# A change to a kernel

A Trainium2 kernel in Tile. Each change is traced through the code before it is run; then its result is given, and at the end why.

## The inputs

From the reference program:

~~~python
D_MODEL = 1024
BATCH = 1
SEQ = 256
DEPTH = 1
EPS = 1e-6
CONV_WIDTH = D_MODEL
CONV_K = 3
GDN_HEADS = 8
GDN_DK = 128
GDN_DV = 128
GDN_CONV_K = 4
GDN_CHUNK = 64
GDN_QK = GDN_HEADS * GDN_DK
GDN_VW = GDN_HEADS * GDN_DV
D_FF = 256 * ((8 * D_MODEL // 3 + 255) // 256)
FFN_CONV_K = 3
IN_SPLITS = (CONV_WIDTH, CONV_WIDTH, CONV_WIDTH, GDN_QK, GDN_QK, GDN_VW, GDN_VW, GDN_HEADS, GDN_HEADS, D_MODEL, D_MODEL)
IN_WIDTH = sum(IN_SPLITS)
N_HEADS_A = 8
HEAD_DIM_A = 64
ROPE_DIM_A = HEAD_DIM_A // 4
NOPE_DIM_A = HEAD_DIM_A - ROPE_DIM_A
KV_RANK = 128
IDX_HEADS = 8
IDX_DIM = 32
IDX_ROPE_DIM = IDX_DIM // 4
TOPK_MAX = 256
N_HEADS_B = 8
HEAD_DIM_B = 64
WIDTH_A = N_HEADS_A * HEAD_DIM_A
WIDTH_B = N_HEADS_B * HEAD_DIM_B
MIX_WIDTH = WIDTH_A + WIDTH_B
Q_BLOCK = 128
ROPE_THETA = 500000.0
PEER_HEADS = 8
N_KEYS = 128
N_EXPERTS = N_KEYS * N_KEYS
PEER_KEY_DIM = 128
PEER_TOPK = 16
PEER_CHUNK = 128
IN_COLS = sum(IN_SIZES)
_drawn_inputs = setup_inputs
def setup_inputs(seed=0):
    out = dict(first_inputs(seed))
    for name, value in second_inputs(seed + 1).items():
        if name != "x":
            out[name + "_2"] = value
    return out
def setup_inputs(seed=0):
    import zlib
    import numpy as np
    out = dict(_drawn_inputs(seed))
    spreads = {}
    factors = {'gdn_norm_g': 5.913,
     'norm_ffn_g': 3.335,
     'g_mix_2': 2.732,
     'g_kv_2': 7.882,
     'g_out_a_2': 8.0,
     'g_out_b_2': 8.0,
     'g_ffn_2': 5.813}
    for name, (base, spread) in spreads.items():
        noise = np.random.default_rng([zlib.crc32(name.encode()), seed]).standard_normal(out[name].shape)
        drawn = base * np.exp(spread * noise) if base else spread * noise
        out[name] = jnp.asarray(drawn.astype(out[name].dtype))
    for name, factor in factors.items():
        out[name] = (out[name] * factor).astype(out[name].dtype)
    return out
~~~

## The kernel

This version passes the check below. Parts that the changes do not touch are left out, as marked.

~~~python
import math
from contextlib import ExitStack
import concourse.bass as bass
import concourse.tile as tile
from concourse import mybir
from concourse._compat import with_exitstack
F32 = mybir.dt.float32
F32R = mybir.dt.float32r
F16 = mybir.dt.float16
I32 = mybir.dt.int32
U32 = mybir.dt.uint32
AF = mybir.ActivationFunctionType
OP = mybir.AluOpType
AX = mybir.AxisListType
PSUM = bass.MemoryType.PSUM
P = 128
S = 256
D = 1024
KT = 8
EPS = 1e-6
# ... lines 21 to 30 left out
CC = {"ident": (0, 128), "iota": (128, 128), "tri": (256, 128), "lvl": (384, 384), "cneg": (768, 512),
      "eye16": (1280, 256)}
class Stream:
    def __init__(self, nc, pool, entries, la, sa, raw_bufs, part_bufs):
        self.nc, self.pool, self.e = nc, pool, entries
        self.la, self.sa = la, sa
        self.raw_bufs, self.part_bufs = raw_bufs, part_bufs
        self.raws, self.parts = {}, {}
        self.il = self.isp = self.ig = 0
        self.due, self.owed = [], []
        self.hook = None
        self.late = False
        self.limit = self.hold = len(entries)
# ... lines 44 to 54 left out
        t = self.pool.tile([P, 1024], F32, tag="raw", name=f"raw{self.il}", bufs=self.raw_bufs)
# ... lines 56 to 76 left out
    def low(self):
        while self.owed and self.owed[0][0] <= self.hold:
            self.nc.vector.tensor_sub(*self.owed.pop(0)[1])
    def fill(self):
        if self.owed:
            i, aps = self.owed.pop(0)
            n = aps[0].shape[-1]
            if n > 512:
                self.owed.insert(0, (i, [x[:, n // 2:] for x in aps]))
                aps = [x[:, :n // 2] for x in aps]
            self.nc.vector.tensor_sub(*aps)
    def get(self):
        self.low()
        self.pump()
        i = self.ig
        if i == 0 or not self.late:
            self.low()
        self.ig += 1
        self.run(i)
        self.mid()
        return self.parts.pop(i)
# ... lines 98 to 100 left out
    def later(self, n, fn, *args):
        self.due.append((self.ig + n - 1, fn, args))
    def run(self, upto):
        while True:
# ... lines 105 to 108 left out
            for _, fn, args in k:
                fn(*args)
    def flush(self):
        while self.due:
            self.run(min(d[0] for d in self.due))
class Background:
    def __init__(self, steps=1):
        self.now, self.steps, self.gens = 0, steps, []
    def add(self, gen, wait=0):
        self.gens.append([self.now + wait, gen])
    def step(self):
        i = min(range(len(self.gens)), key=lambda k: self.gens[k][0])
# ... lines 121 to 127 stand in the diff
            if self.gens and min(g[0] for g in self.gens) <= self.now:
                self.step()
    def drain(self):
# ... lines 131 to 139 stand in the diff
            nc.gpsimd.dma_start(dump[name], t)
    perm = ctx.enter_context(tc.tile_pool(name="perm", bufs=1, reuse_waits="tile"))
    wpool = ctx.enter_context(tc.tile_pool(name="wpool", bufs=1, reuse_waits="tile"))
# ... lines 143 to 147 left out
    def add(name, j, n=1024):
        ent.append((a[name][j], n))
# ... lines 150 to 173 left out
    W = Stream(nc, wpool, ent, la=5, sa=2, raw_bufs=3, part_bufs=4)
# ... lines 175 to 191 left out
    ident, iota = (cst[:, CC[k][0]:CC[k][0] + 128] for k in ("ident", "iota"))
# ... lines 193 to 211 left out
        nc.vector.tensor_scalar(m, src, scale, eps, op0=OP.mult, op1=OP.add)
# ... lines 213 to 216 left out
    class Mean:
        def __init__(self, pool, name, eps=EPS):
            self.parts = pool.tile([P, 3], F32, name=name)
            self.eps, self.name = eps, name
# ... lines 221 to 228 left out
        def last(self):
# ... lines 230 to 245 left out
        nc.tensor.matmul(o, lh, rl, start=False, stop=False)
# ... lines 247 to 250 left out
        for kt in range(KT):
# ... lines 252 to 255 left out
    def gemm_a2(act, outs):
        parts = [W.get(), W.get()]
        ah, al = act
        for q in range(4):
            if q:
                W.mid()
            for o, (hi, lo) in zip(outs, parts):
                for kt in (2 * q, 2 * q + 1):
                    c = slice(kt * P, (kt + 1) * P)
                    mm3(o, hi[:, c], lo[:, c], ah[:, kt, :], al[:, kt, :], kt == 0, kt == KT - 1)
    def gemm_b(act, outs, k0, first, last, n=512):
        hi, lo = W.get()
        ah, al = act
        for kk in range(2):
            for t in range(2):
# ... lines 271 to 274 left out
                mm3(outs[t], ah[:, k0 + kk, ts], al[:, k0 + kk, ts], hi[:, c], lo[:, c],
                    first and kk == 0, (last[t] if isinstance(last, tuple) else last) and kk == 1)
    def gemm_p(n, passes, done=None):
        W.limit = W.ig + 4
        if n > 2:
            W.hold = W.ig + 2
        parts = [W.get() for _ in range(n)]
        for p, products in enumerate(passes):
            for i, (hi, lo) in enumerate(parts):
                if p or i:
                    W.mid()
                for o, (ah, al), c, first, last in products(i):
                    mm3(o, ah, al, hi[:, c], lo[:, c], first, last)
# ... lines 288 to 290 left out
            if done:
                done(p)
        W.limit = W.hold = len(W.e)
    def rows2(act, o, k0, t, first, last, n=512, c0=0):
        ts, c1 = slice(t * P, (t + 1) * P), c0 + o.shape[-1]
        return [(o, [a_[:, k0 + kk, ts] for a_ in act], slice(kk * n + c0, kk * n + c1), first and kk == 0, last and kk == 1)
                for kk in range(2)]
    def scaled(pool, x, r, name):
        xn = pool.tile([P, D], F32, name=name, tag="xn", bufs=2)
        for q in range(2):
            c, d = slice(q * 256, (q + 1) * 256), slice(512 + q * 256, 768 + q * 256)
            nc.vector.tensor_scalar(xn[:, c], x[:, c], r, None, op0=OP.mult)
# ... lines 303 to 309 stand in the diff
                nc.tensor.transpose(pts[q][:, kk, t * P:(t + 1) * P], xn[t][:, kt * P:(kt + 1) * P], ident)
        for q, pt in enumerate(pts):
            ks = slice(2 * q, 2 * q + 2)
            if B is None:
                for kk in range(2):
                    kt = 2 * q + kk
                    nc.scalar.activation(hh[:, kt], pt[:, kk], AF.Copy, scale=A[:, kt:kt + 1])
                for kk in range(2):
                    kt = 2 * q + kk
                    nc.vector.scalar_tensor_tensor(hl[:, kt], pt[:, kk], A[:, kt:kt + 1], hh[:, kt].bitcast(F32),
                                                   op0=OP.mult, op1=OP.subtract)
            else:
                f = pool.tile([P, 2, S], F32, tag="fmtmp", bufs=2, name=f"{name}f{q}")
                for kk in range(2):
                    kt = 2 * q + kk
                    if q % 2:
                        nc.scalar.activation(f[:, kk], pt[:, kk], AF.Identity, scale=A[:, kt:kt + 1], bias=B[:, kt:kt + 1])
                    else:
                        nc.vector.tensor_scalar(f[:, kk], pt[:, kk], A[:, kt:kt + 1], B[:, kt:kt + 1], op0=OP.mult, op1=OP.add)
                split_from(hh[:, ks], hl[:, ks], f)
            if after:
                after(q)
    def ada(chunks, bufs, acc, bank, pace, lag):
        todo = [(n, kt) for n in chunks for kt in range(8)]
        def load(i):
            if i < len(todo):
                n, kt = todo[i]
                nc.sync.dma_start(bufs[i % len(bufs)], a["w_ada"][n, kt])
# ... lines 338 to 340 left out
        for i, (n, kt) in enumerate(todo):
            src = bufs[i % len(bufs)]
            if kt == 0:
                nc.vector.tensor_scalar(acc, src, cact[:, 0:1], None, op0=OP.mult)
            else:
                nc.vector.scalar_tensor_tensor(acc, src, cact[:, kt:kt + 1], acc, op0=OP.mult, op1=OP.add)
            if kt == 7 and n in (2, 5):
                nc.sync.dma_start(src[0:1], a["b_ada"][:, n * D:(n + 1) * D])
# ... lines 349 to 355 stand in the diff
                for q in range(2):
                    c = slice(q * 512, (q + 1) * 512)
                    pg = yield from bank(None)
# ... lines 359 to 361 left out
                    yield from bank(pg)
# ... lines 363 to 365 left out
            else:
                k = (0, 1, None, 2, 3)[n]
                m = mods[:, k * 8:k * 8 + 8]
                pm = yield from bank(None)
# ... lines 370 to 373 left out
                yield from bank(pm)
                if k % 2:
                    nc.vector.scalar_tensor_tensor(m, m, 1.0, pc("gmix2" if k == 1 else "gffn2"), op0=OP.add, op1=OP.mult)
    with ExitStack() as b1:
        with ExitStack() as s1:
            ps = s1.enter_context(tc.tile_pool(name="psA", bufs=1, reuse_waits="tile", space=PSUM))
            warm = ps.tile([P, P], F32, tag="g", bufs=4, name="warm")
            for _ in range(WARM):
                nc.tensor.matmul(warm, ones, ones, start=True, stop=True)
            with tc.tile_pool(name="n1", bufs=1, reuse_waits="tile") as n1:
                jk = [n1.tile([P, D], F32, name=f"jk{t}") for t in range(2)]
                ss = n1.tile([P, 2], F32, name="ss")
                nc.scalar.activation(jk[0], xt[0], AF.Square, accum_out=ss[:, 0:1])
                nc.vector.scalar_tensor_tensor(jk[1], xt[1], 1.0, xt[1], op0=OP.mult, op1=OP.mult, accum_out=ss[:, 1:2])
# ... lines 388 to 390 left out
                xn = [scaled(n1, xt[t], r[:, t:t + 1], f"h{t}") for t in range(2)]
                W.low()
                norm_fm(xn, n1, ps, "g", 4, pc("gmix1"), None, "h", lambda q: W.start(1 + q // 2) if q % 2 else None, True)
# ... lines 394 to 399 left out
            gq = sg_.enter_context(tc.tile_pool(name="gq", bufs=1, reuse_waits="tile"))
# ... lines 401 to 452 left out
            sol, done = {}, {"qk": 0, "L": 0, "v": 0, "S": 0}
            room = [2]
            bg = Background(2)
            def bank(nm, n=4):
                assert room[0] >= 0
                return ps.tile([P, n, P], F32, tag="s", bufs=4, name=nm)
# ... lines 459 to 568 left out
            def norms():
# ... lines 570 to 575 left out
                bk = gq.tile([P, 2, 8], F32, name="bk")
# ... lines 577 to 617 left out
            def gdn(g):
                hs = (2 * g, 2 * g + 1)
                sy = [(c, h) for c in range(2) for h in hs]
                L, AT, X = Ls[:, 4 * g:4 * g + 4], ATs[g], Xs[:, 4 * g:4 * g + 4]
                dk0 = sol["dk0"]
                def sb(nm, tag):
# ... lines 624 to 640 left out
                for l in range(3):
# ... lines 642 to 671 left out
                    if l == 1:
                        while done["v"] < 2 * g + 2 or "bk" not in sol:
                            yield 1
                        bk, rq, nbe, qe = (sol[n] for n in ("bk", "rq", "nbe", "qe"))
# ... lines 676 to 763 left out
            def share(tile):
# ... lines 765 to 770 left out
                return ps.tile([P, 512], F32, tag="s", bufs=4, name=f"pada{W.ig}")
# ... lines 772 to 802 left out
            def bank_g(nm, *shape):
                return ps.tile([P, *shape], F32, tag="g", bufs=4, name=nm)
# ... lines 805 to 839 left out
            bg.drain()
# ... lines 841 to 855 left out
            bg.drain()
# ... lines 857 to 859 left out
            fp = b1.enter_context(tc.tile_pool(name="fp", bufs=1, reuse_waits="tile"))
# ... lines 861 to 863 left out
            xn = [None, None]
            ends = [ps.tile([P, S], F32, tag="s", bufs=4, name=f"pwoe{i}") for i in range(2)]
            def add_o(t, i, src, c=None):
                c = c or PIECES[i]
                jk = fp.tile([P, 512], F32, tag="jkh", bufs=2, name=f"jo{t}{i}")[:, :c.stop - c.start]
# ... lines 869 to 896 left out
        with ExitStack() as s2:
            ps = s2.enter_context(tc.tile_pool(name="psF", bufs=1, reuse_waits="tile", space=PSUM))
# ... lines 899 to 904 left out
            def spare(tile):
                yield 0
                return None if tile is not None else ps.tile([P, 512], F32, tag="pu", bufs=4, name=f"fada{W.ig}")
# ... lines 908 to 982 left out
            bg.drain()
            W.hook = None
            nc.vector.tensor_mul(anf, mods[:, 8:16], pc("nfc"))
            sh1, sc1, sh2, sc2 = (mods[:, i * 8:i * 8 + 8] for i in range(4))
# ... lines 987 to 997 left out
            def y_trans(t):
                pts = []
                for q in range(2):
                    pt = ps.tile([P, 4, P], F32, tag="pu", bufs=4, name=f"yT{t}{q}")
                    for kk in range(4):
                        kt = 4 * q + kk
# ... lines 1004 to 1006 left out
            def y_affine(t, pts):
                fs = []
                for q, pt in enumerate(pts):
                    f = fp.tile([P, 4, P], F32, tag="yf", bufs=4, name=f"yf{t}{q}")
                    for kk in range(4):
                        kt = 4 * q + kk
# ... lines 1013 to 1027 left out
            def end_f(p):
                half = slice(512, 1024)
                if p == 0:
# ... lines 1031 to 1035 left out
                    sy[0][1].last()
# ... lines 1037 to 1041 left out
                if p == 3:
# ... lines 1043 to 1047 left out
                    sy[1][1].last()
                    W.fill()
                    wf[1] = scaled(fp, xt[1], sy[1][1].r, "yn1")
                    for t in range(2):
                        sy[t][0].early(1 + t)
                        sy[t][0].last()
# ... lines 1054 to 1073 left out
    with ExitStack() as b2:
        ps = b2.enter_context(tc.tile_pool(name="psB", bufs=1, reuse_waits="tile", space=PSUM))
        ap = b2.enter_context(tc.tile_pool(name="ap", bufs=1, reuse_waits="tile"))
        def gbank(nm):
# ... lines 1078 to 1090 stand in the diff
        nc.gpsimd.memset(wuk, 0.0)
        nc.gpsimd.dma_start(wuk[:, :, 0:48], a["w_uk"])
# ... lines 1093 to 1111 left out
        have = {}
        def tell(what):
# ... lines 1114 to 1120 stand in the diff
            nc.vector.tensor_mul(t1, x2, sn_)
            nc.vector.tensor_mul(dst1, x1, cs_)
# ... lines 1123 to 1131 left out
        def index():
            yield from need(X=1, tables=1)
            ci, si = cn[:, :, 0:8:2], sn[:, :, 0:8:2]
            iq = X[:, :, 144:400].rearrange("p t (h d) -> p t h d", h=8)
            nc.scalar.activation(ik4[:, :, 0, 8:32], X[:, :, 408:432], AF.Copy)
            rope(ik4[:, :, 0, 0:4], ik4[:, :, 0, 4:8], X[:, :, 400:404], X[:, :, 404:408], ci, si, [P, 2, 4], "ik")
            yield 1
            for t in range(2):
                nc.scalar.activation(iqr[:, t, :, 8:32], iq[:, t, :, 8:32], AF.Copy)
            nc.vector.tensor_copy(ik4[:, :, 1:4, :], ik4[:, :, 0:1, :].to_broadcast([P, 2, 3, 32]))
            rope(iqr[:, :, :, 0:4], iqr[:, :, :, 4:8], iq[:, :, :, 0:4], iq[:, :, :, 4:8],
# ... lines 1143 to 1152 stand in the diff
                                        iqr[:, t, 4 * g:4 * g + 4, :].rearrange("p a b -> p (a b)"), ident)
# ... lines 1154 to 1175 stand in the diff
                    prev_ = cneg[:, t, :nk] if h == 0 else score[t][:, :nk]
                    nc.vector.scalar_tensor_tensor(score[t][:, :nk], rl[:, i, :nk], iw[:, t, h:h + 1], prev_,
# ... lines 1178 to 1184 stand in the diff
                yield 1
            nc.vector.tensor_scalar(addm[t][:, :nk], w_, -2.0e38, NEG, op0=OP.is_gt, op1=OP.mult)
            yield 1
            nc.vector.tensor_add(addm[t][:, :nk], addm[t][:, :nk], cneg[:, t, :nk])
# ... lines 1189 to 1191 left out
        def latent():
            yield from need(X=1, tables=1)
# ... lines 1194 to 1200 left out
            for t in range(2):
                nc.scalar.activation(latn[:, t], X[:, t, 0:128], AF.Copy, scale=r[:, t:t + 1])
# ... lines 1203 to 1217 stand in the diff
                    nc.tensor.matmul(pt[:, c], wuk[:, 2 * j:2 * j + 2, :].rearrange("p a b -> p (a b)"), latT, start=True, stop=False)
                    for t in range(2):
                        nc.tensor.matmul(pt[:, i * S + t * P:i * S + (t + 1) * P], krp[:, t].rearrange("p a b -> p (a b)"),
# ... lines 1221 to 1232 stand in the diff
            ft = ap.tile([P, 2, 8], F32, name="ft")
            yield from need(X=1)
# ... lines 1235 to 1237 left out
            nc.scalar.activation(ft, ft, AF.Exp, scale=-1.0)
            nc.scalar.activation(ft, ft, AF.Ln, bias=1.0)
            yield 4
            nc.vector.scalar_tensor_tensor(fl, fl, 0.0, ft, op0=OP.min, op1=OP.subtract)
# ... lines 1242 to 1254 stand in the diff
            yield from need(qa=1, tables=1)
            for t in range(2):
                nc.scalar.activation(qr[:, t, :, 0:48], qa[:, t, :, 16:64], AF.Copy)
            rope(qr[:, :, :, 48:56], qr[:, :, :, 56:64], qa[:, :, :, 0:8], qa[:, :, :, 8:16],
# ... lines 1259 to 1265 stand in the diff
                        nc.tensor.transpose(pt[:, i * S + t * P:i * S + (t + 1) * P],
# ... lines 1267 to 1282 stand in the diff
                qq, kk = (qT, kT) if b == 0 else (qb, kb)
                o = pl[:, i]
                nc.tensor.matmul(o[:, :nk], qq[r, h // 2, t * P:(t + 1) * P], kk[r, h // 2, :nk], start=True, stop=(b == 0))
                if b == 1:
                    f0 = fm8[:, 0, h:h + 1].to_broadcast([P, P])
                    nc.tensor.matmul(o[:, :P], f0, tri, start=False, stop=(t == 0))
                    if t == 1:
# ... lines 1290 to 1296 stand in the diff
                for i in range(2):
# ... lines 1298 to 1326 stand in the diff
            v = va if b == 0 else vb
            for i in range(2):
                h = hp + 2 * i
# ... lines 1330 to 1346 stand in the diff
            yield 2
# ... lines 1348 to 1361 stand in the diff
            tell(f"M{b}")
        def attend(b, stride):
            if b:
                yield from need(F=1, b=1)
            else:
                yield from need(I=2, qT=1, kv=1)
            for t in (1, 0):
                for hp in HP:
                    bg.add(unit(b, t, hp))
                    yield stride[t]
# ... lines 1372 to 1380 stand in the diff
        bg.add(ada(ADA_2, aw[:2], aw[2], lend, ADA2, 4), ADA2S)
        W.hook = bg
# ... lines 1383 to 1393 left out
        pq = [gbank(f"pqa{t}") for t in range(2)]
# ... lines 1395 to 1401 left out
        for dst, nm in ((qb, "q"), (kb, "k")):
            for jj in range(2):
                pb = gbank(f"p{nm}b{jj}")
# ... lines 1405 to 1407 left out
        pv = [gbank(f"pvb{t}") for t in range(2)]
# ... lines 1409 to 1414 left out
        W.flush()
# ... lines 1416 to 1426 stand in the diff
            c = c or PIECES[i]
            res(src, c, t)
            jk = ap.tile([P, 512], F32, tag="jkh", bufs=2, name=f"jw{t}{i}")[:, :c.stop - c.start]
            nc.scalar.activation(jk, xt[t][:, c], AF.Square, scale=D ** -0.5, accum_out=ssp[t].part(i))
        for n in range(2):
# ... lines 1432 to 1434 left out
                gemm_b(H, pz, 2 * q, q == 0, q == 1)
# ... lines 1436 to 1442 stand in the diff
        bg.add(borrow())
        dmp("oa", oo[0].rearrange("p a b -> p (a b)"))
        dmp("ob", oo[1].rearrange("p a b -> p (a b)"))
        pz = [[pbank(f"pwa0{t}") for t in range(2)], gbank("pwa10")]
        until("banks", 1)
        ends = [have.pop(f"end{i}")[:, :S] for i in range(2)]
# ... lines 1449 to 1453 left out
        def end_w(p):
# ... lines 1455 to 1459 left out
            if p == 3:
                res_sq(1, 1, ends[0])
                ssp[0].last()
                ssp[1].early()
            if p == 4:
                res_sq(1, 2, ends[1])
                xn[0] = scaled(ap, xt[0], ssp[0].r, "h20")
                ssp[1].last()
                W.fill()
                xn[1] = scaled(ap, xt[1], ssp[1].r, "h21")
                W.fill()
        gemm_p(3, [lambda i, z=z: rest(i, *z) for z in ((0, pz[0][0], 0), (0, pz[0][1], 1), (1, pz[1], 0), (1, ends[0], 1),
                                                        (1, ends[1], 1, 256))], end_w)
        W.late = True
        W.flush()
# ... lines 1475 to 1481 stand in the diff
    b12.close()
    with ExitStack() as b3:
        pp = b3.enter_context(tc.tile_pool(name="pp", bufs=1, reuse_waits="tile"))
        H2 = (hh, hl)
        act = pp.tile([P, P, S], F32, name="act")
        with ExitStack() as s4:
            rp = s4.enter_context(tc.tile_pool(name="rp", bufs=1, reuse_waits="tile"))
            ps = s4.enter_context(tc.tile_pool(name="psU", bufs=1, reuse_waits="tile", space=PSUM))
# ... lines 1490 to 1495 left out
            ready = [0]
            progress = [0, 0]
            owed = []
            def pay():
                while owed:
                    o, i = owed.pop()
                    nc.scalar.activation(o, i, AF.Copy)
            def router():
# ... lines 1504 to 1506 left out
                for h in range(8):
                    while ready[0] <= h:
                        yield None
                    qf = qfs.pop(h)
                    pss = [ps.tile([P, 2, P], F32, tag="s", bufs=5, name=f"pss{h}{s}") for s in range(2)]
# ... lines 1512 to 1572 left out
                ri = rp.tile([P, 2, 8], F32, name="ri")
# ... lines 1574 to 1588 left out
                for t in range(2):
                    pl = ps.tile([P, 3, P], F32, tag="s", bufs=5, name=f"psl{t}")
# ... lines 1591 to 1633 left out
            def evict_u(c, pb):
                pay()
                T = progress[1]
# ... lines 1637 to 1660 left out
            for c2 in range(64):
                heads = range(2 * c2 // PQ, 2 * c2 // PQ + 1 if 2 * c2 % PQ == 0 and 2 * c2 < 8 * PQ else 0)
                pqs = [ps.tile([P, S], F32, tag="g", bufs=3, name=f"ppq{h}") for h in heads]
                pb = ps.tile([P, 2, S], F32, tag="g", bufs=3, name=f"pu{c2}")
# ... lines 1665 to 1679 left out
        with ExitStack() as s5:
# ... lines 1681 to 1688 left out
            def fixed(tile):
                if tile is None:
# ... lines 1691 to 1695 left out
            def last():
                nc.gpsimd.dma_start(gf, bass.AP(tensor=a["g_final"].tensor, offset=a["g_final"].offset, ap=[[0, P], [1, D]]))
                for t in range(2):
# ... lines 1699 to 1704 stand in the diff
            ssp = [Mean(gp, f"ssl{t}") for t in range(2)]
            def v_part(o, c, w, part, t, cols, first=False):
                (wh, wl), (hi, lo) = w, part
                ts = slice(t * P, (t + 1) * P)
                mm3(o, wh[:, ts], wl[:, ts], hi[:, cols], lo[:, cols], c == 0 or first, c == 127 or (c == 123 and o is pa[1][1]))
            ws = [wsplit(0)]
            for c in range(124):
                ws.append(wsplit(c + 1))
                w = ws.pop(0)
# ... lines 1714 to 1717 left out
            bg.drain()
# ... lines 1719 to 1725 left out
            def square(t, j, c):
                nc.scalar.activation(yo[t][:, c], xo[t][:, c], AF.Square, scale=D ** -0.5, accum_out=ssp[t].part(j))
                nc.vector.tensor_mul(zo[t][:, c], xo[t][:, c], gf[:, c])
            def finish(t):
                for n in range(2):
                    for e, c in enumerate((slice(n * 256, n * 256 + 256), slice(n * 256 + 512, n * 256 + 768))):
                        if e == 0:
                            nc.vector.tensor_scalar(zo[t][:, c], zo[t][:, c], ssp[t].r, None, op0=OP.mult)
                        else:
                            nc.scalar.activation(zo[t][:, c], zo[t][:, c], AF.Copy, scale=ssp[t].r)
# ... lines 1736 to 1763 left out
BG2 = 4
# ... lines 1765 to 1775 left out
def _consts():
    import numpy as np
    i = np.arange(P)
    ident = (i[:, None] == i[None, :])
# ... lines 1780 to 1783 left out
        same = (i[:, None] >> (l + 1)) == (i[None, :] >> (l + 1))
# ... lines 1785 to 1806 left out
    for nm, c0 in (("w_bg", 0), ("w_cg", 1024), ("w_xv", 2048), ("w_q", 3072), ("w_k", 4096), ("w_v", 5120),
                   ("w_ga", 7184), ("w_gb", 8208)):
# ... lines 1809 to 1837 left out
    for nm, k in (("A_log", "gdn_A_log"), ("dt_bias", "gdn_dt_bias"),
                  ("norm_final_g", "norm_final_g"), ("b_forget", "b_forget_2"), ("g_final", "g_final_2")):
# ... lines 1840 to 1842 left out
def kernel(**inputs):
# ... lines 1844 to 1848 left out
    arrays, args = {}, {}
    for name, v in _layout(inputs).items():
        arrays[f"in_{name}_dram"] = v
        args[name] = nc.dram_tensor(f"in_{name}_dram", v.shape, mybir.dt.from_np(v.dtype), kind="ExternalInput").ap()
# ... lines 1853 to 1857 left out
~~~

## The check

Each version is built for the chip and then run in the instruction-level simulator with its race detector on. The run must end, and the outputs must be finite and agree with the reference within bounds. A version can fail by a data race, a semaphore race, a deadlock, NaN or inf, wrong values, a read of memory that it has not written, or a refusal by the build. The simulator fills memory that was never written with NaN and refuses most reads of bytes that still belong to an earlier tile. Tile gives a tile its slot at its first write; tiles of one tag take their slots in the order in which the code first writes them, while other ready work may be reordered; a deadlock over slots is found when the kernel is built.

## Change 1, to the kernel above

~~~diff
--- before.py
+++ after.py
@@ -121,7 +121,7 @@
         t, gen = self.gens.pop(i)
         n = next(gen, "end")
         if n != "end":
-            self.gens.append([self.now + (n or 0), gen])
+            self.gens.append([self.now + abs(n or 0), gen])
     def __call__(self):
         self.now += 1
         for _ in range(self.steps):
@@ -131,9 +131,78 @@
         while self.gens:
             self.now = max(self.now, min(g[0] for g in self.gens))
             self.step()
+class Planned:
+    def __init__(self, plan, name, engine):
+        self.plan, self.name, self.engine = plan, name, engine
+    def __getattr__(self, op):
+        fn = getattr(self.engine, op)
+        def call(*args, **kw):
+            self.plan.count(self.name, op, args)
+            return fn(*args, **kw)
+        return call
+class Plan:
+    def __init__(self, nc):
+        self.nc = nc
+        self.clock = {"tensor": 0.0, "vector": 0.0, "scalar": 0.0}
+        self.end = 0.0
+        self.tensor, self.vector, self.scalar = (Planned(self, n, getattr(nc, n)) for n in ("tensor", "vector", "scalar"))
+    def __getattr__(self, name):
+        return getattr(self.nc, name)
+    @property
+    def now(self):
+        return self.clock["tensor"]
+    def count(self, name, op, args):
+        n = max(math.prod(x.shape[1:]) for x in args if hasattr(x, "shape"))
+        if name == "tensor":
+            if op == "transpose":
+                t = 2 * P / 2400
+            else:
+                n = math.prod(args[0].shape[1:])
+                t = max(n, 64) * (1 if args[2].dtype == F32R and n >= 256 else 4) / 2400
+        else:
+            t = n / 960 + 0.07 if name == "vector" else n / 1400 + 0.21
+        begin = max(self.clock[name], self.end if name == "tensor" else self.now)
+        if name != "tensor":
+            begin = max(begin, self.end + 0.1 if self.last != name else 0)
+        self.clock[name] = begin + t
+        self.end, self.last = begin + t, name
+    end, last = 0.0, None
+class Timed:
+    TICKS = 0.64
+    def __init__(self, plan):
+        self.plan, self.gens, self.n = plan, [], 0
+    def add(self, gen, wait=0, rank=0):
+        self.n += 1
+        self.gens.append([self.plan.now + wait * self.TICKS, rank, self.n, gen])
+    def step(self):
+        p = self.plan
+        i = min((k for k in range(len(self.gens)) if self.gens[k][0] <= p.now), key=lambda k: self.gens[k][1:3])
+        t, rank, num, gen = self.gens.pop(i)
+        begin = p.now
+        p.end, p.last = 0.0, None
+        n = next(gen, "end")
+        done, some = p.end + 0.2, p.last is not None
+        p.end, p.last = 0.0, None
+        if n != "end":
+            n = n or 0
+            t = max(done, begin - n * self.TICKS) if n < 0 else done if some else begin + n * self.TICKS
+            self.gens.append([t, rank, num, gen])
+    def ready(self):
+        return self.gens and min(g[0] for g in self.gens) <= self.plan.now
+    def __call__(self):
+        c = self.plan.clock
+        while self.ready():
+            self.step()
+    def skip(self):
+        c = self.plan.clock
+        c["tensor"] = max(c["tensor"], min(g[0] for g in self.gens))
+        self.step()
+    def drain(self):
+        while self.gens:
+            self.skip()
 @with_exitstack
 def tile_kernel(ctx: ExitStack, tc: tile.TileContext, a, out, dump=None):
-    nc = tc.nc
+    nc = Plan(tc.nc)
     ctx.enter_context(tc.manual_schedule())
     def dmp(name, t):
         if dump and name in dump:
@@ -303,7 +372,7 @@
             nc.scalar.activation(xn[:, d], x[:, d], AF.Copy, scale=r)
         return xn
     def norm_fm(xn, pool, ps, tag, bufs, A, B, name, after=None, first=False):
-        pts = [ps.tile([P, 2, S], F32, tag=tag, bufs=bufs, name=f"{name}T{q}") for q in range(4)]
+        pts = [ps.tile([P, 2, S], F32, tag=tag, bufs=bufs, name=f"{name}T{q}") for q in range(4)] if ps else tag
         for t, q in [(t, q) for t in range(2) for q in range(4)] if not first else [(t, q) for q in range(4) for t in range(2)]:
             for kk in range(2):
                 kt = 2 * q + kk
@@ -349,7 +418,7 @@
                 yield 2 * lag
                 nc.vector.tensor_add(acc[0:1], acc[0:1], src[0:1])
             load(i + len(bufs))
-            yield pace if kt < 7 else pace + 4
+            yield -pace if kt < 7 else -pace - 4
             if kt < 7:
                 continue
             if n in (2, 5):
@@ -1078,13 +1147,15 @@
             return ps.tile([P, 512], F32, tag="g", bufs=2, name=nm)
         def pbank(nm):
             return ps.tile([P, 512], F32, tag="po", bufs=2, name=nm)
-        bg = Background(BG2)
-        room = [4]
-        def sbank(nm):
-            while room[0] < 1:
-                yield 1
-            room[0] -= 1
-            return ps.tile([P, 512], F32, tag="s", bufs=4, name=nm)
+        bg = Timed(nc)
+        sbanks = [ps.tile([P, 512], F32, name=f"sb{i}") for i in range(4)]
+        room = [(0.0, i) for i in range(4)]
+        def sbank():
+            while not room or min(room)[0] > nc.now:
+                yield 0.3
+            return sbanks[room.pop(room.index(min(room)))[1]]
+        def give(bank):
+            room.append((nc.end + 0.1, sbanks.index(bank)))
         wuv = ap.tile([P, 512], F32, name="wuv")
         nc.gpsimd.dma_start(wuv, a["w_uv"])
         wuk = ap.tile([P, 8, 64], F32, name="wuk")
@@ -1114,7 +1185,7 @@
             have[what] = have.get(what, 0) + 1
         def need(**kw):
             while any(have.get(k, 0) < v for k, v in kw.items()):
-                yield 1
+                yield 0.5
         def rope(dst1, dst2, x1, x2, cs_, sn_, shp, nm):
             t1 = ap.tile(shp, F32, tag="rp" + nm, bufs=2, name="rp1" + nm)
             t2 = ap.tile(shp, F32, tag="rp" + nm, bufs=2, name="rp2" + nm)
@@ -1143,10 +1214,10 @@
                  ci[:, :, None, :].to_broadcast([P, 2, 8, 4]), si[:, :, None, :].to_broadcast([P, 2, 8, 4]), [P, 2, 8, 4], "iq")
             nc.vector.tensor_scalar(iw, X[:, :, 432:440], 8.0 ** -0.5, None, op0=OP.mult)
             yield 5
-            ptk = yield from sbank("ptik")
+            ptk = yield from sbank()
             for t in range(2):
                 nc.tensor.transpose(ptk[:, t * P:(t + 1) * P], ik4[:, t].rearrange("p a b -> p (a b)"), ident)
-            ptq = yield from sbank("ptiq")
+            ptq = yield from sbank()
             for g in range(2):
                 for t in range(2):
                     nc.tensor.transpose(ptq[:, g * S + t * P:g * S + (t + 1) * P],
@@ -1154,22 +1225,22 @@
             yield 3
             nc.scalar.activation(ikT, ptk[:, :S], AF.Copy)
             nc.scalar.activation(iqT.rearrange("p a b -> p (a b)"), ptq, AF.Copy)
-            room[0] += 2
+            give(ptk), give(ptq)
             for t in (1, 0):
                 bg.add(chosen(t), 3 - t)
         def chosen(t):
             nk = (t + 1) * P
             rls = {}
             for h2 in range(4):
-                pd2 = yield from sbank(f"pidx{t}{h2}")
-                pd2 = pd2.rearrange("p (a b) -> p a b", a=2)[:, :, :nk]
+                pb2 = yield from sbank()
+                pd2 = pb2.rearrange("p (a b) -> p a b", a=2)[:, :, :nk]
                 r = slice(32 * h2, 32 * h2 + 32)
                 for i in range(2):
                     nc.tensor.matmul(pd2[:, i], iqT[r, i, t * P:(t + 1) * P], ikT[r, :nk], start=True, stop=True)
                 yield 3
-                rl = ap.tile([P, 2, S], F32, tag="rl", bufs=2, name=f"rl{t}{h2}")
+                rl = ap.tile([P, 2, S], F32, tag=f"rl{t}", bufs=1, name=f"rl{t}{h2}")
                 nc.scalar.activation(rl[:, :, :nk], pd2, AF.Relu, scale=32.0 ** -0.5)
-                room[0] += 1
+                give(pb2)
                 yield 1
                 for i in range(2):
                     h = h2 + 4 * i
@@ -1178,7 +1249,7 @@
                                                    op0=OP.mult, op1=OP.add)
             w_ = score[t][:, :nk]
             for r in range(8):
-                m8 = ap.tile([P, 8], F32, tag="m8", bufs=4, name=f"m8{t}{r}")
+                m8 = ap.tile([P, 8], F32, tag=f"m8{t}", bufs=2, name=f"m8{t}{r}")
                 nc.vector.max(m8, w_)
                 yield 1
                 nc.vector.match_replace(w_, m8, w_, MARK)
@@ -1203,15 +1274,15 @@
             rope(krp[:, :, 0, 48:56], krp[:, :, 0, 56:64], X[:, :, 128:136], X[:, :, 136:144], cn, sn, [P, 2, 8], "kr")
             nc.vector.tensor_copy(krp[:, :, 1, 48:64], krp[:, :, 0, 48:64])
             yield 6
-            ptl = yield from sbank("ptlat")
+            ptl = yield from sbank()
             for t in range(2):
                 nc.tensor.transpose(ptl[:, t * P:(t + 1) * P], latn[:, t], ident)
             yield 4
             nc.scalar.activation(latT, ptl[:, :S], AF.Copy, scale=pc("gkv", 0))
-            room[0] += 1
+            give(ptl)
             yield 3
             for j2 in range(2):
-                pt = yield from sbank(f"ptk{j2}")
+                pt = yield from sbank()
                 for i in range(2):
                     j = 2 * j2 + i
                     c = slice(i * S, (i + 1) * S)
@@ -1221,12 +1292,12 @@
                                          ident, start=False, stop=(t == 1))
                 yield 4
                 nc.scalar.activation(kT[:, 2 * j2:2 * j2 + 2].rearrange("p a b -> p (a b)"), pt, AF.Copy)
-                room[0] += 1
-                pt = yield from sbank(f"ptva{j2}")
+                give(pt)
+                pt = yield from sbank()
                 nc.tensor.matmul(pt, latT[:, j2 * P:(j2 + 1) * P], wuv, start=True, stop=True)
                 yield 4
                 nc.scalar.activation(va[:, j2], pt, AF.Copy)
-                room[0] += 1
+                give(pt)
             tell("kv")
         def forget():
             fl = ap.tile([P, 2, 8], F32, name="fl")
@@ -1242,13 +1313,13 @@
             yield 1
             nc.vector.tensor_scalar(fm8, fl, -8.0, None, op0=OP.mult)
             yield 4
-            pcq = yield from sbank("pcq")
+            pcq = yield from sbank()
             nc.tensor.matmul(pcq[:, 0:8], tri, fl[:, 0], start=True, stop=True)
             nc.tensor.matmul(pcq[:, 8:16], ones, fl[:, 0], start=True, stop=False)
             nc.tensor.matmul(pcq[:, 8:16], tri, fl[:, 1], start=False, stop=True)
             yield 4
             nc.vector.tensor_scalar(cq8.rearrange("p a b -> p (a b)"), pcq[:, :16], 8.0, None, op0=OP.mult)
-            room[0] += 1
+            give(pcq)
             tell("F")
         qr = ap.tile([P, 2, 8, 64], F32, name="qr")
         def queries():
@@ -1259,7 +1330,7 @@
                  cn[:, :, None, :].to_broadcast([P, 2, 8, 8]), sn[:, :, None, :].to_broadcast([P, 2, 8, 8]), [P, 2, 8, 8], "qr")
             yield 4
             for j2 in range(2):
-                pt = yield from sbank(f"ptq{j2}")
+                pt = yield from sbank()
                 for i in range(2):
                     for t in range(2):
                         j = 2 * j2 + i
@@ -1267,16 +1338,22 @@
                                             qr[:, t, 2 * j:2 * j + 2, :].rearrange("p a b -> p (a b)"), ident)
                 yield 3
                 nc.scalar.activation(qT[:, 2 * j2:2 * j2 + 2].rearrange("p a b -> p (a b)"), pt, AF.Copy)
-                room[0] += 1
+                give(pt)
             tell("qT")
         oo = [ap.tile([P, 2, 512], F32, name=f"oo{b}") for b in range(2)]
         rsum = ap.tile([P, 2, 2, 8], F32, name="rsum")
         po_ = {}
         HP = (0, 1, 4, 5)
+        slots = [[ap.tile(shape, F32, name=f"u{nm}{i}") for nm, shape in
+                  (("lg", [P, 2, S]), ("pT", [P, 4, P]), ("mx", [P, 2]), ("m8", [P, 2]))] for i in range(4)]
         def unit(b, t, hp):
             nk, n = (t + 1) * P, t + 1
-            pl = yield from sbank(f"pl{b}{t}{hp}")
-            pl = pl.rearrange("p (a k) -> p a k", a=2)
+            while not slots:
+                yield 0.3
+            slot = slots.pop()
+            lg, pT, mx, m8 = slot
+            bk = yield from sbank()
+            pl = bk.rearrange("p (a k) -> p a k", a=2)
             for i in range(2):
                 h = hp + 2 * i
                 r = slice(64 * (h % 2), 64 * (h % 2) + 64)
@@ -1290,7 +1367,6 @@
                         nc.tensor.matmul(o[:, P:S], f0, ones, start=False, stop=False)
                         nc.tensor.matmul(o[:, P:S], fm8[:, 1, h:h + 1].to_broadcast([P, P]), tri, start=False, stop=True)
             yield 4
-            lg = ap.tile([P, 2, S], F32, tag="lg", bufs=3, name=f"lg{b}{t}{hp}")
             if b == 0:
                 nc.vector.tensor_tensor(lg[:, :, :nk], pl[:, :, :nk], addm[t][:, None, :nk].to_broadcast([P, 2, nk]), op=OP.add)
             else:
@@ -1298,29 +1374,25 @@
                     h = hp + 2 * i
                     nc.vector.scalar_tensor_tensor(lg[:, i, :nk], pl[:, i, :nk], cq8[:, t, h:h + 1], cneg[:, t, :nk],
                                                    op0=OP.add, op1=OP.add)
-            room[0] += 1
+            give(bk)
             yield 1
-            mx = ap.tile([P, 2], F32, tag="mx", bufs=4, name=f"mx{b}{t}{hp}")
             nc.vector.tensor_reduce(mx, lg[:, :, :nk], axis=AX.X, op=OP.max, negate=True)
             yield 1
-            m8 = ap.tile([P, 2], F32, tag="mx8", bufs=4, name=f"mx8{b}{t}{hp}")
             nc.vector.tensor_scalar(m8, mx, 0.125, None, op0=OP.mult)
             yield 1
-            p = ap.tile([P, 2, S], F32, tag="pp", bufs=3, name=f"pp{b}{t}{hp}")
             for i in range(2):
                 h = hp + 2 * i
-                nc.scalar.activation(p[:, i, :nk], lg[:, i, :nk], AF.Exp, bias=m8[:, i:i + 1], scale=0.125,
+                nc.scalar.activation(lg[:, i, :nk], lg[:, i, :nk], AF.Exp, bias=m8[:, i:i + 1], scale=0.125,
                                      accum_out=rsum[:, b, t, h:h + 1])
             yield 3
-            pt = yield from sbank(f"ppt{b}{t}{hp}")
+            pt = yield from sbank()
             for i in range(2):
                 for s in range(n):
                     c = (i * n + s) * P
-                    nc.tensor.transpose(pt[:, c:c + P], p[:, i, s * P:(s + 1) * P], ident)
+                    nc.tensor.transpose(pt[:, c:c + P], lg[:, i, s * P:(s + 1) * P], ident)
             yield 4
-            pT = ap.tile([P, 4, P], F32, tag="pT", bufs=3, name=f"pT{b}{t}{hp}")
             nc.scalar.activation(pT[:, :2 * n].rearrange("p a b -> p (a b)"), pt[:, :2 * n * P], AF.Copy)
-            room[0] += 1
+            give(pt)
             yield 3
             if (b, t) not in po_:
                 po_[b, t] = (gbank if b else pbank)(f"po{b}{t}")
@@ -1330,17 +1402,18 @@
                 for s in range(n):
                     nc.tensor.matmul(po_[b, t][:, h * 64:(h + 1) * 64], pT[:, i * n + s], v[:, s, h * 64:(h + 1) * 64],
                                      start=(s == 0), stop=(s == t))
+            slots.append(slot)
             tell(f"u{b}{t}")
             if have[f"u{b}{t}"] == 4:
                 tell(f"O{b}")
                 bg.add(mixed(b, t), 4)
         def mixed(b, t):
-            ri = ap.tile([P, 8], F32, tag="ri", bufs=2, name=f"ri{b}{t}")
+            ri = ap.tile([P, 8], F32, tag="ri", bufs=4, name=f"ri{b}{t}")
             nc.vector.reciprocal(ri, rsum[:, b, t])
             nc.vector.tensor_mul(oo[b][:, t].rearrange("p (h d) -> p h d", h=8),
                                  po_[b, t].rearrange("p (h d) -> p h d", h=8), ri[:, :, None].to_broadcast([P, 8, 64]))
             yield 2
-            jk_ = ap.tile([P, 512], F32, tag="jk", bufs=2, name=f"jk{b}{t}")
+            jk_ = ap.tile([P, 512], F32, tag="jk", bufs=4, name=f"jk{b}{t}")
             ss = sumsq(oo[b][:, t], jk_, f"oss{b}{t}")
             yield 2
             r = rsqrt_col(ss, 1, 1.0 / 512, EPS, f"or{b}{t}")
@@ -1348,14 +1421,14 @@
             nc.vector.tensor_scalar(jk_, oo[b][:, t], r, None, op0=OP.mult)
             yield 3
             g4 = pc("goa" if b == 0 else "gob")
-            pt = yield from sbank(f"pto{b}{t}")
-            pt = pt.rearrange("p (j q) -> p j q", j=4)
+            bk = yield from sbank()
+            pt = bk.rearrange("p (j q) -> p j q", j=4)
             for j in range(4):
                 nc.tensor.transpose(pt[:, j], jk_[:, j * P:(j + 1) * P], ident)
             yield 4
-            f = ap.tile([P, 4, P], F32, tag="of", bufs=2, name=f"of{b}{t}")
+            f = ap.tile([P, 4, P], F32, tag="of", bufs=4, name=f"of{b}{t}")
             nc.vector.tensor_mul(f, pt, g4[:, :, None].to_broadcast([P, 4, P]))
-            room[0] += 1
+            give(bk)
             sl = (slice(None), slice(4 * b, 4 * b + 4), slice(t * P, (t + 1) * P))
             yield 1
             split_from(hh[sl], hl[sl], f)
@@ -1372,9 +1445,9 @@
         aw = [ap.tile([P, D], F32, name=f"aw{i}") for i in range(3)]
         def lend(tile):
             if tile is not None:
-                room[0] += 1
+                give(tile)
                 return
-            return (yield from sbank(f"abank{W.ig}"))
+            return (yield from sbank())
         tell("tables")
         for gen in (index(), latent(), queries(), forget(), attend(0, STRIDE), attend(1, STRIDE)):
             bg.add(gen)
@@ -1416,11 +1489,11 @@
         ev()
         def until(what, n):
             while have.get(what, 0) < n:
-                bg()
+                bg.skip()
         ssp = [Mean(ap, f"ssw{t}") for t in range(2)]
         xn = [None, None]
         def res(src, c, t):
-            g = ap.tile([P, 512], F32, tag="of", bufs=2, name=f"gw{t}")[:, :c.stop - c.start]
+            g = ap.tile([P, 512], F32, tag="of", bufs=4, name=f"gw{t}")[:, :c.stop - c.start]
             nc.vector.tensor_mul(g, src, grow[:, c])
             nc.vector.tensor_add(xt[t][:, c], xt[t][:, c], g)
         def res_sq(t, i, src, c=None):
@@ -1436,7 +1509,7 @@
             W.later(1, lambda pz=pz, n=n: [res(pz[t], slice(n * 512, (n + 1) * 512), t) for t in range(2)])
         def borrow():
             for i in range(2):
-                have[f"end{i}"] = (yield from sbank("pwe0")) if i == 0 else gbank("pwe1")
+                have[f"end{i}"] = (yield from sbank()) if i == 0 else gbank("pwe1")
             tell("banks")
         W.flush()
         until("M1", 2)
@@ -1475,7 +1548,7 @@
         bg.drain()
         W.hook = None
         dmp("x4", xt[0])
-        norm_fm(xn, ap, ps, "s", 4, sc2, sh2, "h2", lambda q: W.fill() if q < 2 else None)
+        norm_fm(xn, ap, None, [x.rearrange("p (k s) -> p k s", k=2) for x in sbanks], 4, sc2, sh2, "h2", lambda q: W.fill() if q < 2 else None)
         W.late = False
         for t in range(2):
             nc.gpsimd.dma_start(xdr[t], xt[t])
@@ -1699,6 +1772,7 @@
                     nc.gpsimd.dma_start(xo[t], xdr[t])
                 yield from ada((5,), vaw[:1], vaw[1], fixed, 6, 3)
                 nc.gpsimd.dma_start(grow2, gdr[1])
+            bg = Background()
             bg.add(last(), 32)
             W.hook = bg
             W.late = False
~~~

### Trace

**Step 1, the hunks in order.**
- `Background.step`: the requeue time becomes `abs(n or 0)`.
- New `Planned`, `Plan`, `Timed`; `nc = Plan(tc.nc)` wraps the tensor, vector and scalar builders.
- `norm_fm`: `pts` may be a passed list.
- `ada`: yields `-pace` or `-pace - 4`.
- psB: tag "s" with 4 bufs becomes four lasting banks `sb0..sb3`; `room` becomes a list of (time, index).
- `sbank()` loses its name argument; `give` replaces each `room[0] += 1`.
- `chosen`: tags `rl0`/`rl1` with 1 buf, `m80`/`m81` with 2.
- `unit`: tags lg, pp, pT, mx, mx8 become four `slots`; Exp is done in place.
- `mixed`: ri, jk, of go from 2 to 4 bufs.
- `lend`, `until`, `res`, `borrow`, the h2 `norm_fm` call and a new `bg = Background()` before `last()`.

**Step 2, the wrapper.** `__getattr__` on `Plan` runs only for absent names, so `nc.sync`, `nc.gpsimd` and `dram_tensor` reach the real object. `Planned.call` forwards `fn(*args, **kw)` unchanged. Can `count` raise? `max(...)` needs one positional argument with a shape, and matmul needs `args[2].dtype`. The printed calls pass operands positionally: `matmul(warm, ones, ones, ...)`, `activation(jk[0], xt[0], ...)`, `tensor_sub(*aps)`. `self.last` is read before any instruction, and the class line `end, last = 0.0, None` supplies it. Calls on the left-out lines cannot be checked.

**Step 3, negative yields.** `yield -pace if kt < 7 else -pace - 4` parses as one conditional. In `Background`, `abs` restores the old value. In `Timed`, n < 0 gives `t = max(done, begin - n * TICKS)`, a later time. No driver sees a past time.

**Step 4, does `Timed` terminate?** `__call__` loops while some time is at most `plan.now`. A waiting generator yields 0.3 with no instruction: t = begin + 0.192, past now. One that issued instructions gets `p.end + 0.2`. `begin` for vector and scalar is at least `now`, and a tensor instruction sets now to its own end, so `done` exceeds now as well. A bare zero yield, if `STRIDE` had one, repeats only as often as `attend` has units, eight times. `skip` raises the tensor clock to the earliest time, so `min` in `step` always has a candidate. `until("M1", 2)` calls `skip` while generators are still queued, because the tell comes from one of them.

**Step 5, bank accounting.** Trips by hand: `index` takes ptk, then ptq, and gives both. `chosen` takes `pb2`, keeps the unrearranged tile and gives it after Relu. `latent` takes ptl, gives it, then pt four times, each given. `unit` takes `bk`, gives it after lg is written, then takes pt and gives it after pT. `mixed` takes and gives `bk`. Every `give` receives the tile itself, not the rearranged view, so `sbanks.index` finds it. `lend` gives `pg` or `pm` as received, provided the left-out lines of `ada` do not rebind them.

Could holders block each other? Only `index` wants a second bank while holding one; the others reach `give` without another bank. `borrow` keeps one for `end0`, leaving three. Slots: a unit holds a slot while it waits for a bank, and no bank holder waits for a slot, since a slot is taken first. No cycle appears.

**Step 6, bank reuse on the machine.** With lasting tiles, the next writer of `sb2` follows the last reader in trace order, and Tile tracks the write-after-read on that tile. The model time in `room` affects only order, never safety. Is stale PSUM data added to? Each group begins with `start=True` or a transpose. By the Trainium skill's PSUM page `first_mm` clears the bits over the bank and overwrites, so earlier content of the lasting bank does not enter. Two groups in one `pl` run one after the other (i=0 complete, then i=1), so clearing does no harm. Banks: g 2 + po 2 + four sb = 8, exactly full; `name=f"sb{i}"` without a tag follows the idiom of `aw{i}` and `oo{b}`, all live at once.

**Step 7, slots in `unit`.** For t=0, nk=128: lg columns 0..127 are written, Exp runs in place on them, and transposes read s=0 only; pT entries 0..1 are written and read at `i * n + s` = 0, 1. For t=1 all 256 columns and four blocks are. In-place Exp uses the same access pattern for input and output on ScalarE; m8 is computed from the earlier reduction, and lg has no other reader of the raw logits. `slots.append(slot)` follows the last matmul in trace order, so the next unit's DVE write to lg comes after the PE transposes and the PE read of pT; both hazards lie on the same tile and are tracked.

**Step 8, tagged tiles under new interleaving.** A deadlock needs a tile first written before an older holder's last use in queue order. `rl{t}`: the two `scalar_tensor_tensor` reads of trip h2 precede the Relu of trip h2+1 in the same generator. `m8{t}`: max and match_replace alternate on VectorE. Four `mixed` can be open; ri, jk and of now have 4. `gw` shares "of", and each `gw` is read out inside `res`, so it releases at once. The tiles of `sumsq` and `rsqrt_col` are left out. `po_[1, t]` takes g only after `need(F=1, b=1)`, and `pwa10` comes after `until("M1", 2)`, when both are released. The `pz` of the loop over n is left out.

**Step 9, data order.** `attend(0)` needs I=2, qT, kv; `attend(1)` needs F, b; `mixed` starts at the fourth unit. These are counts, independent of pace. What about results that no count guards? `mods` for h2 is read after `bg.drain()`. The producer of `grow` for `res` stands on left-out lines; if it sits in `ADA_2`, only a left-out wait would guard it.

**Step 10, `norm_fm` for h2.** All four banks are viewed as [128, 2, 256]; `ends[0]` lives in one, but `res_sq` in `end_w` and the later flush come earlier in the trace, so the transposes wait for those reads. The pool psB is still open.

**Step 11, the last stage.** `bg = Background()` is bound after the b2 generators drained; steps falls from 4 to 1, but one generator with pace 6 needs one step per call, and `bg.drain()` ends it.

**Step 12, space.** Removed: 9 × 2048 = 18432 plus small tiles. Added: 8 × 2048 = 16384 plus small tiles, and 2 × 2048 each for jk and of. Net is about +6 KiB in `ap`. The total cannot be formed from the printed lines.

**Step 13, weighing.** No certain fault was found. The riskiest new access is the PE writing a reused `sb` bank or a slot's lg; trace order after `give(bk)` and `slots.append(slot)`, with Tile's tracking of one lasting tile, closes it. What remains is possible only: the 6 KiB of growth, a helper tag with few slots, or a left-out positional argument. The forecast is that it passes.

Verdict before the run: it passes the check (chance of passing: 73 in 100).

### Result

The version passed the check.

## Why change 1 passed

A near version deadlocked:

~~~text
DeadlockException: Deadlock detected!
Tile raw187_7749 (needed by I-7750, InstDMACopy from kernel.py::56) is waiting for a slot of tag 'raw' of pool 'wpool' (bufs=3); all of that tag's slots are held by raw184_7210, raw185_7231, raw186_7254.
Tile lg101_7391 (needed by I-7392, InstTensorScalarPtr from kernel.py::141) is waiting for a slot of tag 'lg' of pool 'ap' (bufs=3); all of that tag's slots are held by lg100_7366, lg114_7327, lg115_7346.
If the tiles on a line above must be live at the same time, raise bufs= for their tag or give some of them another tag.
  line 1925, in kernel: with _tile.TileContext(nc) as tc:
~~~

From that version to this one (the hunks that bear on the fault; 6 others are left out):

~~~diff
--- before.py
+++ after.py
@@ -1345,6 +1345,12 @@
         po_ = {}
         HP = (0, 1, 4, 5)
+        slots = [[ap.tile(shape, F32, name=f"u{nm}{i}") for nm, shape in
+                  (("lg", [P, 2, S]), ("pT", [P, 4, P]), ("mx", [P, 2]), ("m8", [P, 2]))] for i in range(4)]
         def unit(b, t, hp):
             nk, n = (t + 1) * P, t + 1
+            while not slots:
+                yield 0.3
+            slot = slots.pop()
+            lg, pT, mx, m8 = slot
             bk = yield from sbank()
             pl = bk.rearrange("p (a k) -> p a k", a=2)
@@ -1362,5 +1368,4 @@
                         nc.tensor.matmul(o[:, P:S], fm8[:, 1, h:h + 1].to_broadcast([P, P]), tri, start=False, stop=True)
             yield 4
-            lg = ap.tile([P, 2, S], F32, tag="lg", bufs=3, name=f"lg{b}{t}{hp}")
             if b == 0:
                 nc.vector.tensor_tensor(lg[:, :, :nk], pl[:, :, :nk], addm[t][:, None, :nk].to_broadcast([P, 2, nk]), op=OP.add)
@@ -1372,14 +1377,11 @@
             give(bk)
             yield 1
-            mx = ap.tile([P, 2], F32, tag="mx", bufs=4, name=f"mx{b}{t}{hp}")
             nc.vector.tensor_reduce(mx, lg[:, :, :nk], axis=AX.X, op=OP.max, negate=True)
             yield 1
-            m8 = ap.tile([P, 2], F32, tag="mx8", bufs=4, name=f"mx8{b}{t}{hp}")
             nc.vector.tensor_scalar(m8, mx, 0.125, None, op0=OP.mult)
             yield 1
-            p = ap.tile([P, 2, S], F32, tag="pp", bufs=3, name=f"pp{b}{t}{hp}")
             for i in range(2):
                 h = hp + 2 * i
-                nc.scalar.activation(p[:, i, :nk], lg[:, i, :nk], AF.Exp, bias=m8[:, i:i + 1], scale=0.125,
+                nc.scalar.activation(lg[:, i, :nk], lg[:, i, :nk], AF.Exp, bias=m8[:, i:i + 1], scale=0.125,
                                      accum_out=rsum[:, b, t, h:h + 1])
             yield 3
@@ -1388,7 +1390,6 @@
                 for s in range(n):
                     c = (i * n + s) * P
-                    nc.tensor.transpose(pt[:, c:c + P], p[:, i, s * P:(s + 1) * P], ident)
+                    nc.tensor.transpose(pt[:, c:c + P], lg[:, i, s * P:(s + 1) * P], ident)
             yield 4
-            pT = ap.tile([P, 4, P], F32, tag="pT", bufs=3, name=f"pT{b}{t}{hp}")
             nc.scalar.activation(pT[:, :2 * n].rearrange("p a b -> p (a b)"), pt[:, :2 * n * P], AF.Copy)
             give(pt)
@@ -1402,4 +1403,5 @@
                     nc.tensor.matmul(po_[b, t][:, h * 64:(h + 1) * 64], pT[:, i * n + s], v[:, s, h * 64:(h + 1) * 64],
                                      start=(s == 0), stop=(s == t))
+            slots.append(slot)
             tell(f"u{b}{t}")
             if have[f"u{b}{t}"] == 4:
~~~

The easiest place to break was the reuse of a unit's buffers once `Timed` sets the interleaving. The rule is from the check and the message: tiles of one tag are first written in code order, and a slot must already be free.

In the near version `lg` was allocated inside `unit` with `bufs=3`, while a unit gives its bank back (`give(bk)`) as soon as `lg` is written, so the banks do not bound the units whose `lg` is live. The message shows the result: `lg101` waits for a slot held by `lg100`, `lg114` and `lg115`. Its first write was placed before a holder's releasing use, the Exp that read `lg` into `p`. Likely that write then blocked the VectorE queue ahead of the older units' reductions. `raw187`, waiting on `raw184` to `raw186`, is likely a knock-on: the splits that free raw tiles stand behind it.

Now a unit passes `while not slots: yield 0.3` before it emits anything, and `slots.append(slot)` comes only after its last matmul. So a reuse is always written after the old contents' last read, and the four lasting `lg` tiles never wait for a slot that another unit's tile holds. Exp in place removes `pp`, and `pT`, `mx` and `m8` come with the slot. A slot is taken before a bank, so no bank holder waits for one.

The first kernel's `lg` with `bufs=3` was likely protected by `Background` pacing; `STRIDE` is not printed.

On a chip. No chip run of this version is shown, and a pass in the simulator leaves that open.

The trace in hindsight. The forecast was right. No step's conclusion proves false, but two are worded wrongly: in step 13 the PE does not write a slot's `lg` (VectorE and then ScalarE do, as the code of `unit` shows), and in step 7 the two hazards lie on two tiles, `lg` and `pT`, each tracked on its own. Steps 5, 7 and 8 decided it: a slot is taken first, it returns after the last matmul, and a deadlock needs a first write placed before an older holder's last use. Step 8 did not apply that rule to the old `lg` tag, which is where the near version failed. Step 12 recounts correctly: 16384 + 8192 - 18432 = 6144 bytes, and the pass settles that this fits. The pass also settles the positional arguments of step 2, the `grow` doubt of step 9 for this schedule, and the helper tags of step 8. Steps 2, 5, 8, 9 and 12 rested partly on left-out lines.

To carry over. When a change lets a model clock choose how generators interleave, check for each pool tag inside them that, while all of that tag's slots are held, a new first write cannot be emitted before an older holder's last use; an explicit free list tested before the first instruction and refilled after the last read gives that order.
